# A change to a kernel

A Trainium2 kernel in raw Bass. Each change is traced through the code before it is run; then its result is given, and at the end why.

## The inputs

From the reference program:

~~~python
D_MODEL = 1024
BATCH = 1
SEQ = 512
DEPTH = 2
ATT_HEADS = 8
ATT_KV_GROUPS = 2
ATT_HPG = ATT_HEADS // ATT_KV_GROUPS
HEAD_DIM = 64
D_ATT = ATT_HEADS * HEAD_DIM
D_KV = ATT_KV_GROUPS * HEAD_DIM
N_BRANCH = 3
CMP_LEN = 32
CMP_STRIDE = 16
CMP_HIDDEN = 256
SLC_BLOCK = 64
SLC_TOPN = 16
WINDOW = 512
Q_BLOCK = 128
SEL_FORCE = 1.0e4
REL_BUCKETS = 32
REL_MAX_DIST = 128
GMLP_GROUPS = 4
GMLP_GROUP_DIM = 64
D_GMLP = GMLP_GROUPS * GMLP_GROUP_DIM
GMLP_CHUNK = 128
SSM_HEADS = 4
SSM_HEAD_DIM = 64
D_SSM = SSM_HEADS * SSM_HEAD_DIM
SSM_GROUPS = 2
SSM_STATE = 128
SSM_CONV = 4
SSM_CHUNK = 256
D_XBC = D_SSM + 2 * SSM_GROUPS * SSM_STATE
D_MIX = D_ATT + D_GMLP + D_SSM
D_ATT_IN = D_ATT + 6 * D_KV + ATT_HEADS * N_BRANCH
D_GMLP_IN = 2 * D_GMLP
D_SSM_IN = D_SSM + D_XBC + SSM_HEADS
D_IN = D_ATT_IN + D_GMLP_IN + D_SSM_IN
D_FF = 2816
N_SUB = 3
ALPHA = (2 * DEPTH) ** 0.25
BETA = (8 * DEPTH) ** -0.25
LN_EPS = 1e-5
_first_inputs = first_inputs
D_MIX_2 = D_MODEL
def setup_inputs(seed=0):
    out = dict(first_inputs(seed))
    for name, value in second_inputs(seed + 1).items():
        if name != "x":
            out[name + "_2"] = value
    return out
def setup_inputs(seed=0):
    import zlib
    import numpy as np
    out = dict(_drawn_inputs(seed))
    spreads = {}
    factors = {'dn_norm_g_2': 5.558, 'sc_norm_g_2': 3.063, 'norm2_g_2': 2.956, 'final_norm_g_2': 2.863}
    for name, (base, spread) in spreads.items():
        noise = np.random.default_rng([zlib.crc32(name.encode()), seed]).standard_normal(out[name].shape)
        drawn = base * np.exp(spread * noise) if base else spread * noise
        out[name] = __import__('jax').numpy.asarray(drawn.astype(out[name].dtype))
    for name, factor in factors.items():
        out[name] = (out[name] * factor).astype(out[name].dtype)
    return out
~~~

## The kernel

This version passes the check below. Parts that the changes do not touch are left out, as marked.

~~~python
import math
from collections import namedtuple
from contextlib import ExitStack, contextmanager
import numpy as np
import concourse.bass as bass
from concourse import mybir
F32 = mybir.dt.float32
F32R = mybir.dt.float32r
ALU = mybir.AluOpType
ACT = mybir.ActivationFunctionType
AX = mybir.AxisListType
P = 128
T = 512
TT = T // P
D = 1024
DT = D // P
F = 2816
FT = F // P
DEPTH = 2
ALPHA = (2 * DEPTH) ** 0.25
LN_EPS = 1e-5
RMS_EPS = 1e-6
HEADS, GROUPS, HD = 8, 2, 64
HPG = HEADS // GROUPS
KV = GROUPS * HD
N_BRANCH = 3
CMP_LEN, CMP_STRIDE, CMP_HID = 32, 16, 256
N_CMP = (T - CMP_LEN) // CMP_STRIDE + 1
BUCKETS, MAX_DIST = 32, 128
# ... lines 30 to 36 left out
D_SSM, SH, SG, NSTATE, SCONV = 256, 4, 2, 128, 4
# ... lines 38 to 44 left out
DH, DHD, DCONV = 4, 128, 4
# ... lines 46 to 74 left out
class Ahead:
    def __init__(self, nc, tag, load, slots=2):
        self.landed = [nc.alloc_semaphore(f"{tag}_ahead{s}") for s in range(slots)]
        self.load = lambda sp: load(sp, self.landed)
@contextmanager
def stage(nc, name, signals, ahead=None):
    names = signals.split()
    sems = [nc.alloc_semaphore(f"{name}_{s}") for s in names]
    with nc.Block(name) as block:
        yield block, namedtuple("Signals", names)(*sems)
    nc.clear_and_free_semaphores(sems + (ahead.landed if ahead else []))
    nc.all_engine_barrier()
def const(nc, value, name):
# ... lines 88 to 95 stand in the diff
    pe.matmul(out, sh, ml, start=False, stop=False, skip_group_check=True)
    return pe.matmul(out, sl, mh, start=False, stop=last, skip_group_check=True)
def low_part(dve, low, value, high):
    return dve.tensor_tensor(low, value, high.bitcast(F32), ALU.subtract)
def chain(engine, sem):
    done = [0]
    def link(instruction):
        done[0] += 1
        instruction.then_inc(sem, 1)
# ... lines 105 to 119 stand in the diff
            with nc.allow_non_contiguous_dma(reason="one vector as columns"):
                sp.dma_start(M.ccol[:], I.c[0].rearrange("(k p) -> p k", p=P)).then_inc(S.c_landed, 16)
            sp.dma_start(M.ident[:], const(nc, np.eye(P), "c_ident")).then_inc(S.consts, 16)
            sp.dma_start(M.ones[:], const(nc, np.ones((P, P)), "c_ones")).then_inc(S.consts, 16)
            for i in range(TT):
                sp.dma_start(M.xr[:, i, :], I.x[0, i * P:(i + 1) * P, :]).then_inc(S.x_landed, 16)
            for l in range(DEPTH):
                sp.dma_start(vectors[0:72, l, :], I.ada_b[l].rearrange("(r n) -> r n", n=P)).then_inc(S.vectors_landed, 16)
                sp.dma_start(vectors[72:96, l, :], I.ln_g[l].rearrange("s (d n) -> (s d) n", n=P)).then_inc(S.vectors_landed, 16)
                sp.dma_start(vectors[96:120, l, :], I.ln_b[l].rearrange("s (d n) -> (s d) n", n=P)).then_inc(S.vectors_landed, 16)
# ... lines 130 to 140 stand in the diff
                for k in (0, 4):
                    pool.dma_start(ada[:, n, k:k + 4], I.ada_w[0].rearrange("(k p) n -> p k n", p=P)[:, k:k + 4, T * c:T * (c + 1)]
                                   ).then_inc(ada_landed[2 * n + k // 4], 16)
        @block.tensor
        def _(pe):
            pe.wait_ge(S.consts, 32)
            pe.wait_ge(S.x_landed, 16 * TT)
            for d in range(DT):
                if d >= 4:
                    pe.wait_ge(S.copied, d - 3)
# ... lines 151 to 153 left out
            pe.wait_ge(S.vectors_landed, 16 * 3 * DEPTH)
            for l in range(DEPTH):
                mm = pe.transpose(M.ps[:, 6, P * l:P * l + 120], vectors[0:120, l, :], M.ident[0:120, 0:120])
            mm.then_inc(S.vectors_turned, 1)
            def ada_column(n):
                c = order[n]
                pe.wait_ge(S.ada_partial, n + 1)
# ... lines 161 to 175 stand in the diff
            act.wait_ge(S.c_landed, 16)
            act.activation(M.ccol[:], M.ccol[:], ACT.Silu).then_inc(S.c_ready, 1)
# ... lines 178 to 186 stand in the diff
            dve.wait_ge(S.c_ready, 1)
            link = chain(dve, S.mod_chain)
            def ada_chunk(n):
# ... lines 190 to 192 left out
                dve.tensor_scalar(part[:, n % 2, :], ada[:, n, 0, :], M.ccol[:, 0:1], None, ALU.mult).then_inc(S.ada_mac, 1)
                for k in range(1, DT):
# ... lines 195 to 197 left out
                    dve.scalar_tensor_tensor(out=part[:, n % 2, :], in0=ada[:, n, k, :], scalar=M.ccol[:, k:k + 1],
                                             in1=part[:, n % 2, :], op0=ALU.mult, op1=ALU.add
                                             ).then_inc(S.ada_mac if k < DT - 1 else S.ada_partial, 1)
            def columns(n):
# ... lines 202 to 207 left out
            def value(d):
                if d >= 4:
                    dve.wait_ge(S.h_ready, d - 3)
                dve.wait_ge(S.copied, d + 1)
                dve.tensor_scalar(h[:, d % 4, :], xT[:, d, :], mod[:, DT + d:DT + d + 1], mod[:, d:d + 1],
                                  ALU.mult, ALU.add).then_inc(S.h_value, 1)
            def low(d):
                dve.wait_ge(S.h_high, d + 1)
                low_part(dve, M.h_low[:, d, :], h[:, d % 4, :], M.h_high[:, d, :]).then_inc(S.h_ready, 1)
            ada_chunk(0)
            dve.wait_ge(S.vectors_turned, 1)
            dve.tensor_copy(M.columns[:], M.ps[:, 6, 0:DEPTH * P].rearrange("p (l n) -> p l n", l=DEPTH)[:, :, 0:120]
                            ).then_inc(S.vectors_copied, 1)
# ... lines 221 to 229 stand in the diff
            ada_chunk(2)
            columns(2)
            for d in range(4):
                low(d)
            ada_chunk(3)
            columns(3)
# ... lines 236 to 242 left out
class Ada:
    def __init__(self, M, I, columns, finished):
        self.columns, self.finished = columns, finished
        self.M, self.I, self.pieces = M, I, len(columns) * (DT // ADA_K)
# ... lines 247 to 264 left out
    def columns_pe(self, pe, S, chunk):
        l, c = self.columns[chunk]
        pe.wait_ge(S.ada_mac, DT * (chunk + 1))
        for q in range(T // P):
            mm = pe.matmul(self.M.ps[:, 7, 4 * c + q:4 * c + q + 1], self.part[:, chunk % 2, q * P:(q + 1) * P],
                           self.M.ones[:, 0:1], start=True, stop=True)
        mm.then_inc(S.ada_column, 1)
# ... lines 272 to 277 left out
    def finish_dve(self, dve, S):
        M = self.M
        link = chain(dve, S.mod_chain)
        dve.wait_ge(S.ada_column, len(self.columns))
        for part, l, s, at in self.places()[0]:
            shift, scale, gate = (M.ps[:, 7, 24 * s + 8 * w:24 * s + 8 * (w + 1)] for w in range(3))
            bias = [M.columns[:, l, 24 * s + 8 * w:24 * s + 8 * (w + 1)] for w in range(3)]
            first, second = M.mod[:, at:at + 8], M.mod[:, at + 8:at + 16]
# ... lines 286 to 299 left out
    def turn_pe(self, pe, S):
        n = self.places()[1]
        pe.wait_ge(S.mod_ready, 1)
        pe.transpose(self.M.ps[0:n, 6, 0:P], self.M.mod[:, 0:n], self.M.ident[:]).then_inc(S.mod_turned, 1)
# ... lines 304 to 307 left out
    def store(self, sp, S):
        sp.wait_ge(S.mod_copied, 1)
        for part, l, s, at in self.places()[0]:
            w, n = (slice(0, 2), 16) if part == "shift" else (slice(2, 3), 8)
            sp.dma_start(self.M.mod_dram[l, s, w].rearrange("w (d n) -> (w d) n", n=P),
                         self.M.mod_rows[at:at + n, :]).then_inc(S.mod_stored, 16)
        sp.wait_ge(S.mod_stored, 16 * len(self.finished))
# ... lines 315 to 321 stand in the diff
        sb = tensors(nc, memory, tag + "_")
        self.nc, self.M, self.I, self.boundary = nc, M, I, boundary
        self.rows = w_down.rearrange("(f p) n -> f p n", p=P)
        self.n = self.rows.shape[0]
        self.raw, self.high, self.low = raw, rows_high, rows_low
        self.raws = len(raw)
        if boundary.kind in ("ln", "ln_rms"):
            self.gate = sb("gate", D)
        self.vec = [sb(f"vec{n}", D) for n in range({"ln": 2, "ln_rms": 3, "rms": 1, "final": 1}[boundary.kind])]
    def landed(self, f):
        return self.rows_landed[f % self.raws]
    def load_vectors(self, sp, S):
        M, I, b = self.M, self.I, self.boundary
        row = lambda ap: ap.partition_broadcast(P)
        if b.kind in ("ln", "ln_rms"):
            sp.dma_start(self.gate[:], row(M.mod_dram[b.layer, b.sub, 2])).then_inc(S.gate_landed, 16)
# ... lines 338 to 344 left out
        for vec, src in zip(self.vec, sources):
            sp.dma_start(vec[:], row(src)).then_inc(S.vec_landed, 16)
    def load_rows(self, sp, S, f):
        if f >= self.raws:
            sp.wait_ge(S.rows_split, f - self.raws + 1)
        sp.dma_start(self.raw[f % self.raws], self.rows[f]).then_inc(self.landed(f), 16)
    def scale_dve(self, dve, S, f):
        if self.boundary.kind in ("ln", "ln_rms"):
# ... lines 353 to 358 left out
        if self.boundary.kind in ("ln", "ln_rms"):
# ... lines 360 to 367 left out
    def products(self, pe, i, f, act_parts):
# ... lines 369 to 372 left out
            cols = slice(c * T, (c + 1) * T)
            mm = product(pe, self.M.ps[:, 2 * i + c, :], (high[:, tokens], low[:, tokens]),
                         (self.high[s][:, cols], self.low[s][:, cols]), f == 0, f == self.n - 1)
# ... lines 376 to 391 stand in the diff
        pe.wait_ge(S.h_ready, i + 1)
        for d in range(DT):
# ... lines 394 to 419 stand in the diff
        act.copy(M.h_high[:, :, i * P:(i + 1) * P], M.ps[:, 2 * i:2 * i + 2, :].rearrange("p c (d n) -> p (c d) n", n=P)
                 ).then_inc(S.h_high, 1)
    def low_norm(self, dve, S, i):
        M = self.M
        tokens = slice(i * P, (i + 1) * P)
# ... lines 425 to 477 stand in the diff
            sp.dma_start(self.boundary.out[0, i * P:(i + 1) * P, :], self.ht[:, i, :]).then_inc(S.out_landed, 16)
        sp.wait_ge(S.out_landed, 16 * TT)
RESIDUAL_SIGNALS = " res_landed residual"
class Residual:
    def __init__(self, nc, memory, tag, M, I, layer, sub):
        sb = tensors(nc, memory, tag + "_")
        self.M, self.I, self.layer, self.sub = M, I, layer, sub
# ... lines 485 to 488 left out
    def tile_dve(self, dve, S, i):
        x, M = self.M.xr[:, i, :], self.M
        dve.wait_ge(S.res_landed, 32)
        dve.tensor_scalar(x, x, M.nmean[:, i:i + 1], M.rstd[:, i:i + 1], ALU.add, ALU.mult).then_inc(S.residual, 1)
        dve.wait_ge(S.residual, 3 * i + 1)
# ... lines 494 to 512 stand in the diff
        down = Down(nc, memory, tag, M, I, boundary, w_down, [rows[:, s, :] for s in range(3)], row_slots(w_high), row_slots(w_low))
        down.rows_landed = [S.rows0_landed, S.rows1_landed, S.rows2_landed]
        down.ht = hid[:, 0:2 * TT, :].rearrange("p (i c) n -> p i (c n)", i=TT)
        res = Residual(nc, memory, tag, M, I, *residual) if residual else None
        if ada:
            ada.slots = rows[:, 0:2].rearrange("p s (k n) -> p s k n", k=ADA_K)
            ada.part = sb("ada_part", 2, T)
# ... lines 520 to 522 left out
        def _(sp):
# ... lines 524 to 536 left out
            if ahead is not None:
                sp.wait_ge(S.wide_split, FT - 1)
# ... lines 539 to 543 left out
        if ada:
            @block.gpsimd
            def _(pool):
                for n in range(ada.pieces):
                    if n >= 2:
                        pool.wait_ge(S.ada_mac, ADA_K * (n - 1))
                    ada.load(pool, S, n)
        ada_last = FT - 7
        ada_at = [f * ada.pieces // ada_last for f in range(ada_last + 1)] if ada else None
        ada_chunks = lambda f: [c for c in range(len(ada.columns)) if ada_at[f - 1] < 4 * (c + 1) <= ada_at[f]]
        @block.tensor
        def _(pe):
            for f in range(FT):
# ... lines 557 to 562 stand in the diff
                    for k in range(DT):
                        pe.wait_ge(S.first_split, k + 1)
                        for which in range(2):
                            mm = product(pe, bank(which), (high[:, which, k], low[:, which, k]),
                                         (M.h_high[:, k, :], M.h_low[:, k, :]), k == 0, k == DT - 1)
                else:
                    pe.wait_ge(S.wide_split, f)
                    for which in range(2):
                        for k in range(DT):
# ... lines 572 to 580 stand in the diff
            for i in (2, 3, 0, 1):
                if i == 0:
                    pe.wait_ge(S.hidden_done, FT)
                mm = down.products(pe, i, 0, (hid_high[:, 0], hid_low[:, 0]))
            mm.then_inc(S.down_done, 1)
            for f in range(1, FT - down.SLOTS):
# ... lines 587 to 592 left out
        def _(act):
            def split(f):
# ... lines 595 to 597 left out
                act.copy(w_high[:, f % 2], M.raw[:, f % 2]).then_inc(S.wide_high, 1)
            def silu(f):
# ... lines 600 to 602 left out
                act.activation(sil[:, f % 2, :], M.ps[:, 2 * (f % 2), :], ACT.Silu).then_inc(S.silu_done, 1)
            def split_rows(f):
                if f == 0:
                    act.wait_ge(S.projected, FT - 1)
                if f == 2:
                    act.wait_ge(S.projected, FT)
                down.high_act(act, S, f)
                act.copy(hid_high[:, f % 4], hid[:, f, :]).then_inc(S.rows_high, 1)
# ... lines 611 to 622 left out
            act.wait_ge(S.hidden_done, FT)
            for f in range(2, FT):
                split_rows(f)
            down.norm_act(act, S)
        @block.vector
        def _(dve):
            def split(f):
# ... lines 630 to 635 stand in the diff
                if f == 0:
                    dve.wait_ge(S.projected, FT - 1)
                dve.wait_ge(S.rows_high, f + 1)
                down.low_dve(dve, S, f)
                low_part(dve, hid_low[:, f % 4], hid[:, f, :], hid_high[:, f % 4]).then_inc(S.rows_split, 1)
            def ada_pieces(f):
                if ada and 1 <= f <= ada_last:
# ... lines 643 to 679 left out
class Chunks:
    WIDTH = 256
    def __init__(self, nc, memory, tag, M, pieces, landed):
        self.M, self.pieces, self.landed = M, pieces, landed
# ... lines 684 to 697 left out
    def first_high(self, act, S):
        act.wait_ge(self.landed[0], self.landings[0])
        cols = slice(0, self.width[0])
        for k in range(DT):
            act.copy(self.high[:, 0, k, cols], self.raw[:, 0, k, cols]).then_inc(S.first_high, 1)
# ... lines 703 to 707 left out
    def round_high(self, act, S, c):
        act.wait_ge(self.landed[c % 2], self.landings[c])
        cols = slice(0, self.width[c])
        act.copy(self.high[:, c % 2, :, cols], self.raw[:, c % 2, :, cols]).then_inc(S.w_high, 1)
# ... lines 712 to 717 left out
def project(nc, M, I, tag, chunks, tiles, others=(), mine=None, ahead=None, dve_steps=None, act_steps=None, residual=None):
# ... lines 719 to 850 left out
def mixer1_local(nc, M, A, I, l, mine, ahead):
    with stage(nc, f"local_{l}", "half_used pos_added pre_ready hidden h_turned h_copied keys_ready taps_padded conv_acc conv_done "
# ... lines 853 to 922 left out
        def _(dve):
# ... lines 924 to 972 left out
            for j in range(2):
                dve.wait_ge(S.half_used, 2 * (j + 1))
                bias = A.cmp_b[0:N_CMP, CMP_HID * j:CMP_HID * (j + 1)]
# ... lines 976 to 991 left out
def mixer1_compressed(nc, M, A):
    with stage(nc, f"cmp_{A.layer}", "bias_init bias_c scores chain shifted probs normed turned turned_copied pv mixed") as (block, S):
        @block.tensor
        def _(pe):
# ... lines 996 to 1008 left out
            for i in range(TT):
                if i >= 2:
                    pe.wait_ge(S.mixed, i - 1)
                for h in range(HEADS):
                    rows = slice(HD * (h // HPG), HD * (h // HPG + 1))
# ... lines 1014 to 1025 left out
        def _(dve):
# ... lines 1027 to 1036 left out
            def probabilities(i):
                s, d = A.score_c[:, i], A.denom_c[:, i, :]
                dve.wait_ge(S.scores, i + 1)
                for g in range(GROUPS):
                    heads = slice(HPG * g, HPG * (g + 1))
# ... lines 1042 to 1073 left out
def mixer1_attention(nc, M, A):
    units = [(i, h) for i in range(TT) for h in range(HEADS)]
    N = len(units)
    with stage(nc, f"attn_{A.layer}", "scores score_biased shifted probs turned slc_copied "
# ... lines 1078 to 1082 left out
        def _(pe):
            def scores(u):
                i, h = units[u]
                g, a = h // HPG, h % HPG
                rows, keys = slice(HD * g, HD * (g + 1)), (i + 1) * P
# ... lines 1088 to 1127 left out
        def _(act):
            def exps(u):
# ... lines 1130 to 1134 left out
                for b in range(2):
                    ins = act.activation(A.probs[:, u % 2, b, 0:keys], A.score[:, u % 2, b, 0:keys], ACT.Exp,
                                         bias=A.shift[:, u % 2, b:b + 1], accum_out=A.sums[:, u % 4, b:b + 1])
                ins.then_inc(S.probs, 1)
            def copy(u):
                i, h = units[u]
                act.wait_ge(S.turned, u + 1)
                if u >= 2:
                    act.wait_ge(S.pv, u - 1)
                act.copy(A.turned[:, u % 2, 0, 0:(i + 1) * P], M.ps[:, 6, 0:(i + 1) * P]).then_inc(S.slc_copied, 1)
# ... lines 1145 to 1150 left out
        def _(dve):
# ... lines 1152 to 1165 left out
            def copy(u):
                i, h = units[u]
                dve.wait_ge(S.turned, u + 1)
                if u >= 2:
                    dve.wait_ge(S.pv, u - 1)
                dve.tensor_copy(A.turned[:, u % 2, 1, 0:(i + 1) * P], M.ps[:, 7, 0:(i + 1) * P]).then_inc(S.win_copied, 1)
# ... lines 1172 to 1196 left out
def mixer1_ssd(nc, M, A):
    hpg = SH // SG
    with stage(nc, f"ssd_{A.layer}", "x_turned x_copied sums_col col_copied sums_row cb diff decay weighted "
# ... lines 1200 to 1255 left out
        def _(dve):
# ... lines 1257 to 1288 left out
            heads = lambda ap: ap.rearrange("p i (h d) -> p i h d", h=SH)
# ... lines 1290 to 1315 left out
def mix_out(nc, M, I, tag, mix, turned, w_out, boundary, mine, ahead):
# ... lines 1317 to 1319 left out
    with ExitStack() as memory, stage(nc, tag, signals, mine) as (block, S):
        sb, sr = tensors(nc, memory, tag + "_"), rounded(nc, memory, tag + "_")
# ... lines 1322 to 1324 left out
        down.rows_landed, down.ht = mine.landed, sb("ht", TT, D)
        tokens = lambda i: slice(i * P, (i + 1) * P)
        bank = lambda i: M.ps[:, 2 * i:2 * i + 2, :].rearrange("p c (d n) -> p (c d) n", n=P)[:, 0:n_mix, :]
# ... lines 1328 to 1353 left out
        def _(act):
            def rows(f):
# ... lines 1356 to 1367 left out
        def _(dve):
            def rows(f):
# ... lines 1370 to 1388 left out
def mixer1(nc, M, I, l, mine, ahead):
    with ExitStack() as outer:
# ... lines 1391 to 1394 left out
        with ExitStack() as memory:
            sb = tensors(nc, memory, f"a{l}_")
            M.bias = sb("bias", HEADS, T)
# ... lines 1398 to 1407 left out
            with ExitStack() as inner:
# ... lines 1409 to 1411 left out
                flat = A.mix[:].rearrange("p i n -> p (i n)")
# ... lines 1413 to 1459 left out
def mixer2_project(nc, M, A, I, l, mine, ahead):
    cols = lambda a, n: slice(a, a + n)
    def copy(engine, dst):
        return lambda e, ps, i: (e.copy if engine == "act" else e.tensor_copy)(dst, ps)
    def rows(first, tile_dst):
# ... lines 1465 to 1518 left out
def mixer2_norms(nc, M, A):
    with stage(nc, f"norms2_{A.layer}", "square_ready square_used summed root_ready inverse_ready spread scaled act_chain dve_chain "
# ... lines 1521 to 1563 left out
        def _(dve):
# ... lines 1565 to 1576 left out
            def scale(g):
# ... lines 1578 to 1607 left out
def mixer2_delta(nc, M, A):
    with stage(nc, f"delta_{A.layer}", "sums chain gains gain_exp g_rows diff decay rows_exp q_scaled kk qk "
# ... lines 1610 to 1613 left out
        heads = lambda ap: ap.rearrange("p (h c) -> p h c", h=DH)
# ... lines 1615 to 1727 left out
        def _(dve):
# ... lines 1729 to 1736 left out
            for i in range(TT):
                D, LT = A.D[:, i], A.LT[:, i]
# ... lines 1739 to 1804 left out
            dve.tensor_scalar(A.root[:], A.root[:], 1.0 / DHD, RMS_EPS, ALU.mult, ALU.add).then_inc(S.root_in, 1)
            link(dve.tensor_tensor(o, o, A.silz[:].rearrange("p i (h d) -> p (i h) d", h=DH), ALU.mult))
            link(dve.tensor_tensor(o, o, A.norm_g[:].unsqueeze(1).to_broadcast([P, TT * DH, DHD]), ALU.mult))
            dve.wait_ge(S.root_ready, 1)
# ... lines 1809 to 1814 left out
        sb = tensors(nc, outer, f"b{l}_")
# ... lines 1816 to 1834 left out
                A.D, A.LT, A.T1 = sb("D", TT, DW), sb("LT", TT, DW), sb("T1", TT, DW)
                A.qk, A.kdec, A.kbg, A.vb = sb("qk", TT, DW), sb("kdec", TT, DW), sb("kbg", TT, DW), sb("vb", TT, DW)
                A.rows, A.state, A.v_new = sb("rows", DW), sb("state", DW), sb("v_new", DW)
# ... lines 1838 to 1841 left out
def program(nc, I, out):
    with ExitStack() as memory:
        sb, sr = tensors(nc, memory, "m_"), rounded(nc, memory, "m_")
        M = Memory()
        M.xr = sb("xr", TT, D)
        M.h_high, M.h_low = sr("h_high", DT, T), sr("h_low", DT, T)
        M.ident, M.tri, M.ones = sb("ident", P), sb("tri", T + 3 * P), sb("ones", P)
        M.raw = sb("raw", 2, 2 * D)
        M.stat, M.nmean, M.rstd = sb("stat", 16), sb("nmean", TT), sb("rstd", 2 * TT)
        M.ps = memory.enter_context(nc.psum_tensor("m_ps", [P, 8, T], F32))
        wide = lambda tag, l, n: ffn_ahead(nc, M, f"{tag}_{l}", I.ffn_w1[l, n], I.ffn_w3[l, n])
        wide2 = lambda l: ffn_ahead(nc, M, f"ffn3_{l}", I.ffn_w_gate_2[l], I.ffn_w_up_2[l])
        with ExitStack() as inner:
            sb = tensors(nc, inner, "m_")
            M.ccol, M.columns, M.mod, M.mod_rows = sb("ccol", DT), sb("columns", DEPTH, 120), sb("mod", 72), sb("mod_rows", P)
            M.tape_dram = nc.dram_tensor("bias_tape", [HEADS, P, T + P], F32, kind="Internal").ap()
# ... lines 1858 to 1871 stand in the diff
                    after = ffn_first = wide("ffn0", 1, 0)
                    boundary = Boundary("ln", l, 2)
                    ada = Ada(M, I, [(0, 16), (0, 17)] + [(1, c) for c in range(6)],
                              [("gate", 0, 2), ("shift", 1, 0), ("gate", 1, 0)])
                else:
                    after = chunks_ahead(nc, M, "proj2_0", mixer2_chunks(I.w_in_2[0]))
# ... lines 1878 to 1884 stand in the diff
        for l in range(DEPTH):
            last = l == DEPTH - 1
            ffn_last = wide2(l)
            mixer2(nc, M, I, l, after, ffn_last)
            if last:
                after, boundary = None, Boundary("final", gain=I.final_norm_g_2, out=out)
# ... lines 1891 to 1897 stand in the diff
          "dn_a_log_2", "dn_dt_bias_2", "dn_norm_g_2", "sc_conv_w_2", "sc_norm_g_2", "w_out_2", "norm2_g_2",
          "ffn_w_gate_2", "ffn_w_up_2", "ffn_w_down_2", "final_norm_g_2"]
def kernel(**inputs):
# ... lines 1901 to 1911 left out
~~~

## The check

Each version is built for the chip and then run in the instruction-level simulator with its race detector on. The run must end, and the outputs must be finite and agree with the reference within bounds. A version can fail by a data race, a semaphore race, a deadlock, NaN or inf, wrong values, a read of memory that it has not written, or a refusal by the build. The simulator fills memory that was never written with NaN and refuses most reads of bytes that still belong to an earlier tile.

## Change 1, to the kernel above

~~~diff
--- before.py
+++ after.py
@@ -88,8 +88,12 @@
     return nc.inline_tensor(np.ascontiguousarray(value, np.float32), name=name).ap()
 def tensors(nc, memory, prefix):
     return lambda name, *shape: memory.enter_context(nc.sbuf_tensor(prefix + name, [P, *shape], F32))
-def rounded(nc, memory, prefix):
-    return lambda name, *shape: memory.enter_context(nc.sbuf_tensor(prefix + name, [P, *shape], F32R))
+PITCH = 256
+def rounded(nc, memory, prefix, shift=0):
+    if shift:
+        memory.enter_context(nc.sbuf_tensor(prefix + "pad", [P, shift // 4], F32, align_bytes=PITCH))
+    return lambda name, *shape: memory.enter_context(
+        nc.sbuf_tensor(prefix + name, [P, *shape], F32R, align_bytes=32 if shift else PITCH))
 def product(pe, out, stationary, moving, first, last):
     (sh, sl), (mh, ml) = stationary, moving
     pe.matmul(out, sh, mh, start=first, stop=False, skip_group_check=True)
@@ -105,15 +109,17 @@
         engine.wait_ge(sem, done[0])
         return instruction
     return link
-def setup(nc, M, I, ahead):
+def setup(nc, M, I, ahead, hid):
     order = [2, 0, 3, 1]
     with stage(nc, "setup", "consts tri_landed onehot x_landed rel_landed mask_row turned copied tape_ready tape_copied "
-               "tape_stored c_landed c_ready vectors_landed vectors_turned vectors_copied "
+               "c_landed c_ready vectors_landed vectors_turned vectors_copied "
                "ada0 ada1 ada2 ada3 ada4 ada5 ada6 ada7 ada_mac ada_partial ada_column mod_chain mod_ready h_value h_high h_ready") as (block, S), ExitStack() as memory:
         sb = tensors(nc, memory, "s_")
-        onehot, tape, relx, vectors = sb("onehot", T + P), sb("tape", T + P), sb("relx", HEADS), sb("vectors", DEPTH, P)
+        onehot, relx, vectors = sb("onehot", T + P), sb("relx", HEADS), sb("vectors", DEPTH, P)
+        flat = hid[:].rearrange("p f n -> p (f n)")
+        tape = flat[:, KEPT * T:KEPT * T + HEADS * (T + P)].rearrange("p (h n) -> p h n", h=HEADS)
         ada, part = sb("ada_chunks", 4, DT, T), sb("ada_part", 2, T)
-        xT, h, mod = sb("xT", DT, T), sb("h", 4, T), sb("mod", 2 * DT)
+        xT, h, mod = hid[:, 0:DT, :], sb("h", 4, T), sb("mod", 2 * DT)
         ada_landed = [S.ada0, S.ada1, S.ada2, S.ada3, S.ada4, S.ada5, S.ada6, S.ada7]
         @block.sync
         def _(sp):
@@ -130,11 +136,11 @@
             sp.dma_start(onehot[0:BUCKETS + 1, :], const(nc, rel_bucket_onehot(), "c_bucket")).then_inc(S.onehot, 16)
             sp.dma_start(relx[0:BUCKETS, :], I.rel_bias).then_inc(S.rel_landed, 16)
             sp.dma_start(M.tri[:], const(nc, triangle(), "c_tri")).then_inc(S.tri_landed, 16)
-            sp.wait_ge(S.tape_copied, 2)
-            sp.dma_start(M.tape_dram, tape[0:HEADS, :].unsqueeze(1).to_broadcast([HEADS, P, T + P])).then_inc(S.tape_stored, 16)
+            sp.wait_ge(S.ada_partial, 2)
             ahead.load(sp)
+            sp.wait_ge(S.tape_copied, 2 * HEADS)
+            sp.dma_start(M.tape_dram.rearrange("h p n -> p h n"), tape).then_inc(M.tape_stored, 16)
             sp.wait_ge(S.tri_landed, 16)
-            sp.wait_ge(S.tape_stored, 16)
         @block.gpsimd
         def _(pool):
             for n, c in enumerate(order):
@@ -161,15 +167,20 @@
                 for q in range(T // P):
                     mm = pe.matmul(M.ps[:, 7, 4 * c + q:4 * c + q + 1], part[:, n % 2, q * P:(q + 1) * P], M.ones[:, 0:1], start=True, stop=True)
                 mm.then_inc(S.ada_column, 1)
+            def tape_rows(h):
+                row = relx[0:BUCKETS + 1, h:h + 1].to_broadcast([BUCKETS + 1, P])
+                if h >= 2:
+                    pe.wait_ge(S.tape_copied, 2 * (h - 1))
+                pe.matmul(M.ps[:, 4 + h % 2, :], row, onehot[0:BUCKETS + 1, 0:T], start=True, stop=True).then_inc(S.tape_ready, 1)
+                pe.matmul(M.ps[:, 6, P * (2 + h % 2):P * (3 + h % 2)], row, onehot[0:BUCKETS + 1, T:T + P],
+                          start=True, stop=True).then_inc(S.tape_ready, 1)
             ada_column(0)
             pe.wait_ge(S.onehot, 16)
             pe.wait_ge(S.rel_landed, 16)
             pe.wait_ge(S.mask_row, 1)
-            pe.matmul(M.ps[0:HEADS, 4, :], relx[0:BUCKETS + 1, :], onehot[0:BUCKETS + 1, 0:T],
-                      start=True, stop=True).then_inc(S.tape_ready, 1)
-            pe.matmul(M.ps[0:HEADS, 5, 0:P], relx[0:BUCKETS + 1, :], onehot[0:BUCKETS + 1, T:T + P],
-                      start=True, stop=True).then_inc(S.tape_ready, 1)
             for n in range(1, 4):
+                for h in range(3 * n - 3, min(3 * n, HEADS)):
+                    tape_rows(h)
                 ada_column(n)
         @block.scalar
         def _(act):
@@ -178,9 +189,19 @@
             for d in range(DT):
                 act.wait_ge(S.turned, d + 1)
                 act.copy(xT[:, d, :], M.ps[:, d % 4, :]).then_inc(S.copied, 1)
-            for d in range(DT):
-                act.wait_ge(S.h_value, d + 1)
-                act.copy(M.h_high[:, d, :], h[:, d % 4, :]).then_inc(S.h_high, 1)
+            def tape_copies(heads):
+                for h in heads:
+                    act.wait_ge(S.tape_ready, 2 * h + 2)
+                    act.copy(tape[:, h, 0:T], M.ps[:, 4 + h % 2, :]).then_inc(S.tape_copied, 1)
+                    act.copy(tape[:, h, T:], M.ps[:, 6, P * (2 + h % 2):P * (3 + h % 2)]).then_inc(S.tape_copied, 1)
+            def high_values(features):
+                for d in features:
+                    act.wait_ge(S.h_value, d + 1)
+                    act.copy(M.h_high[:, d, :], h[:, d % 4, :]).then_inc(S.h_high, 1)
+            tape_copies(range(3))
+            high_values(range(4))
+            tape_copies(range(3, HEADS))
+            high_values(range(4, DT))
         @block.vector
         def _(dve):
             dve.memset(relx[BUCKETS:BUCKETS + 1, :], MASKED).then_inc(S.mask_row, 1)
@@ -221,9 +242,6 @@
             dve.wait_ge(S.vectors_copied, 1)
             columns(0)
             ada_chunk(1)
-            dve.wait_ge(S.tape_ready, 2)
-            dve.tensor_copy(tape[0:HEADS, 0:T], M.ps[0:HEADS, 4, :]).then_inc(S.tape_copied, 1)
-            dve.tensor_copy(tape[0:HEADS, T:T + P], M.ps[0:HEADS, 5, 0:P]).then_inc(S.tape_copied, 1)
             columns(1)
             for d in range(4):
                 value(d)
@@ -315,7 +333,7 @@
 Boundary = namedtuple("Boundary", "kind layer sub gain out", defaults=(None,) * 4)
 DOWN_SIGNALS = (" gate_landed vec_landed rows_scaled rows_high rows_split down_done "
                 "y_ready z_ready mean_ready square_ready shifted var_ready root_ready rstd_ready value_ready h_ready turned h_high "
-                "h_low x_chain out_landed")
+                "h_low x_chain shift_ready hat_ready out_landed")
 class Down:
     SLOTS = 4
     def __init__(self, nc, memory, tag, M, I, boundary, w_down, raw, rows_high, rows_low):
@@ -376,16 +394,17 @@
         return mm
     def last_pe(self, pe, S, parts):
         first = self.n - self.SLOTS
+        twice = self.boundary.kind == "ln_rms"
         for i in range(TT):
             for f in range(first, self.n):
                 if i == 0:
                     pe.wait_ge(S.rows_split, f + 1)
                 mm = self.products(pe, i, f, parts(f))
-                if f == first and i >= 2:
+                if f == first and i >= 2 and not twice:
                     self.turn_pe(pe, S, i - 2)
             mm.then_inc(S.y_ready, 1)
-        self.turn_pe(pe, S, TT - 2)
-        self.turn_pe(pe, S, TT - 1)
+        for i in range(0 if twice else TT - 2, TT):
+            self.turn_pe(pe, S, i)
     def turn_pe(self, pe, S, i):
         if self.boundary.kind == "final":
             return
@@ -394,26 +413,52 @@
             mm = pe.transpose(self.M.ps[:, 2 * i + d // 4, (d % 4) * P:(d % 4 + 1) * P],
                               self.ht[:, i, d * P:(d + 1) * P], self.M.ident[:])
         mm.then_inc(S.turned, 1)
+    def square_act(self, act, S, i, column, bias=None):
+        M = self.M
+        junk = M.ps[:, 2 * i:2 * i + 2, :].rearrange("p c n -> p (c n)")
+        if bias is None:
+            act.activation(junk, M.xr[:, i, :], ACT.Square, accum_out=M.stat[:, column:column + 1]).then_inc(S.square_ready, 1)
+        else:
+            act.activation(junk, M.xr[:, i, :], ACT.Square, bias=bias, accum_out=M.stat[:, column:column + 1]).then_inc(S.square_ready, 1)
+    def root_act(self, act, S, column, n):
+        stat = self.M.stat[:, column:column + 1]
+        act.wait_ge(S.var_ready, n + 1)
+        act.activation(stat, stat, ACT.Sqrt).then_inc(S.root_ready, 1)
     def norm_act(self, act, S):
         M, kind = self.M, self.boundary.kind
-        rounds = 2 if kind == "ln_rms" else 1
+        if kind == "ln_rms":
+            return self.twice_act(act, S)
         for i in range(TT):
-            junk = M.ps[:, 2 * i:2 * i + 2, :].rearrange("p c n -> p (c n)")
-            for r in range(rounds):
-                n = rounds * i + r
-                stat = M.stat[:, 8 * r + i:8 * r + i + 1]
-                if kind.startswith("ln") and r == 0:
-                    act.wait_ge(S.mean_ready, i + 1)
-                    act.activation(junk, M.xr[:, i, :], ACT.Square, bias=M.nmean[:, i:i + 1], accum_out=stat).then_inc(S.square_ready, 1)
-                else:
-                    act.wait_ge(S.x_chain if r else S.z_ready, 3 * (i + 1) if r else i + 1)
-                    act.activation(junk, M.xr[:, i, :], ACT.Square, accum_out=stat).then_inc(S.square_ready, 1)
-                act.wait_ge(S.var_ready, n + 1)
-                act.activation(stat, stat, ACT.Sqrt).then_inc(S.root_ready, 1)
+            if kind == "ln":
+                act.wait_ge(S.mean_ready, i + 1)
+                self.square_act(act, S, i, i, M.nmean[:, i:i + 1])
+            else:
+                act.wait_ge(S.z_ready, i + 1)
+                self.square_act(act, S, i, i)
+            self.root_act(act, S, i, i)
             if i and kind != "final":
                 self.high_norm(act, S, i - 1)
         if kind != "final":
             self.high_norm(act, S, TT - 1)
+    def twice_act(self, act, S):
+        M = self.M
+        for i in range(TT + 1):
+            if i < TT:
+                act.wait_ge(S.mean_ready, i + 1)
+                self.square_act(act, S, i, i, M.nmean[:, i:i + 1])
+            if i:
+                act.wait_ge(S.x_chain, 2 * i)
+                self.square_act(act, S, i - 1, 8 + i - 1)
+            if i < TT:
+                self.root_act(act, S, i, 2 * i - 1 if i else 0)
+                act.wait_ge(S.shift_ready, i + 1)
+                act.activation(M.xr[:, i, :], M.xr[:, i, :], ACT.Identity, scale=M.rstd[:, i:i + 1], bias=M.nmean[:, i:i + 1]
+                               ).then_inc(S.hat_ready, 1)
+            if i:
+                self.root_act(act, S, 8 + i - 1, 2 * i if i < TT else 2 * TT - 1)
+            if i >= 2:
+                self.high_norm(act, S, i - 2)
+        self.high_norm(act, S, TT - 1)
     def high_norm(self, act, S, i):
         M = self.M
         act.wait_ge(S.turned, i + 1)
@@ -425,53 +470,77 @@
         dve.wait_ge(S.h_high, i + 1)
         low_part(dve, M.h_low[:, :, tokens], M.ps[:, 2 * i:2 * i + 2, :].rearrange("p c (d n) -> p (c d) n", n=P),
                  M.h_high[:, :, tokens]).then_inc(S.h_low, 1)
+    def var_dve(self, dve, S, column, n, eps):
+        stat = self.M.stat[:, column:column + 1]
+        dve.wait_ge(S.square_ready, n + 1)
+        dve.tensor_scalar(stat, stat, 1.0 / D, eps, ALU.mult, ALU.add).then_inc(S.var_ready, 1)
+    def rstd_dve(self, dve, S, column, rstd, n):
+        dve.wait_ge(S.root_ready, n + 1)
+        dve.reciprocal(rstd, self.M.stat[:, column:column + 1]).then_inc(S.rstd_ready, 1)
+        dve.wait_ge(S.rstd_ready, n + 1)
+    def mean_dve(self, dve, S, i):
+        M = self.M
+        y, x = M.ps[:, 2 * i:2 * i + 2, :].rearrange("p c n -> p (c n)"), M.xr[:, i, :]
+        dve.wait_ge(S.y_ready, i + 1)
+        dve.tensor_tensor_reduce(x, y, x, 1.0, 0.0, ALU.add, ALU.add, M.stat[:, 4 + i:5 + i]).then_inc(S.z_ready, 1)
+        dve.wait_ge(S.z_ready, i + 1)
+        dve.tensor_scalar(M.nmean[:, i:i + 1], M.stat[:, 4 + i:5 + i], -1.0 / D, None, ALU.mult).then_inc(S.mean_ready, 1)
+        dve.wait_ge(S.mean_ready, i + 1)
     def norm_dve(self, dve, S):
         M, kind = self.M, self.boundary.kind
-        rounds = 2 if kind == "ln_rms" else 1
         dve.wait_ge(S.vec_landed, 16 * len(self.vec))
+        if kind == "ln_rms":
+            return self.twice_dve(dve, S)
         for i in range(TT):
             y = M.ps[:, 2 * i:2 * i + 2, :].rearrange("p c n -> p (c n)")
-            x, ht, nmean = M.xr[:, i, :], self.ht[:, i, :], M.nmean[:, i:i + 1]
-            dve.wait_ge(S.y_ready, i + 1)
-            if kind.startswith("ln"):
-                dve.tensor_tensor_reduce(x, y, x, 1.0, 0.0, ALU.add, ALU.add, M.stat[:, 4 + i:5 + i]).then_inc(S.z_ready, 1)
-                dve.wait_ge(S.z_ready, i + 1)
-                dve.tensor_scalar(nmean, M.stat[:, 4 + i:5 + i], -1.0 / D, None, ALU.mult).then_inc(S.mean_ready, 1)
-                dve.wait_ge(S.mean_ready, i + 1)
-                if kind == "ln":
-                    dve.scalar_tensor_tensor(out=ht, in0=x, scalar=nmean, in1=self.vec[0][:], op0=ALU.add, op1=ALU.mult
-                                             ).then_inc(S.shifted, 1)
+            x, ht, nmean, rstd = M.xr[:, i, :], self.ht[:, i, :], M.nmean[:, i:i + 1], M.rstd[:, i:i + 1]
+            if kind == "ln":
+                self.mean_dve(dve, S, i)
+                dve.scalar_tensor_tensor(out=ht, in0=x, scalar=nmean, in1=self.vec[0][:], op0=ALU.add, op1=ALU.mult
+                                         ).then_inc(S.shifted, 1)
             else:
+                dve.wait_ge(S.y_ready, i + 1)
                 dve.tensor_tensor(x, y, x, ALU.add).then_inc(S.z_ready, 1)
                 dve.wait_ge(S.z_ready, i + 1)
-            for r in range(rounds):
-                n = rounds * i + r
-                stat = M.stat[:, 8 * r + i:8 * r + i + 1]
-                eps = LN_EPS / ALPHA ** 2 if kind.startswith("ln") and r == 0 else RMS_EPS
-                rstd = M.rstd[:, i:i + 1] if r == 0 else M.rstd[:, 4 + i:5 + i]
-                dve.wait_ge(S.square_ready, n + 1)
-                dve.tensor_scalar(stat, stat, 1.0 / D, eps, ALU.mult, ALU.add).then_inc(S.var_ready, 1)
-                dve.wait_ge(S.root_ready, n + 1)
-                dve.reciprocal(rstd, stat).then_inc(S.rstd_ready, 1)
-                dve.wait_ge(S.rstd_ready, n + 1)
-                if kind == "ln_rms" and r == 0:
-                    dve.tensor_scalar(x, x, nmean, rstd, ALU.add, ALU.mult).then_inc(S.x_chain, 1)
-                    dve.wait_ge(S.x_chain, 3 * i + 1)
-                    dve.tensor_tensor(x, x, self.vec[0][:], ALU.mult).then_inc(S.x_chain, 1)
-                    dve.wait_ge(S.x_chain, 3 * i + 2)
-                    dve.tensor_tensor(x, x, self.vec[1][:], ALU.add).then_inc(S.x_chain, 1)
-                    dve.wait_ge(S.x_chain, 3 * i + 3)
+            self.var_dve(dve, S, i, i, LN_EPS / ALPHA ** 2 if kind == "ln" else RMS_EPS)
+            self.rstd_dve(dve, S, i, rstd, i)
             if kind == "ln":
                 dve.wait_ge(S.shifted, i + 1)
                 dve.scalar_tensor_tensor(out=ht, in0=ht, scalar=rstd, in1=self.vec[1][:], op0=ALU.mult, op1=ALU.add
                                          ).then_inc(S.h_ready, 1)
             else:
-                dve.scalar_tensor_tensor(out=ht, in0=x, scalar=rstd, in1=self.vec[-1][:], op0=ALU.mult, op1=ALU.mult
+                dve.scalar_tensor_tensor(out=ht, in0=x, scalar=rstd, in1=self.vec[0][:], op0=ALU.mult, op1=ALU.mult
                                          ).then_inc(S.h_ready, 1)
             if i and kind != "final":
                 self.low_norm(dve, S, i - 1)
         if kind != "final":
             self.low_norm(dve, S, TT - 1)
+    def twice_dve(self, dve, S):
+        M = self.M
+        for i in range(TT + 1):
+            if i < TT:
+                self.mean_dve(dve, S, i)
+            if i:
+                x = M.xr[:, i - 1, :]
+                dve.wait_ge(S.hat_ready, i)
+                dve.tensor_tensor(x, x, self.vec[0][:], ALU.mult).then_inc(S.x_chain, 1)
+                dve.wait_ge(S.x_chain, 2 * i - 1)
+                dve.tensor_tensor(x, x, self.vec[1][:], ALU.add).then_inc(S.x_chain, 1)
+                dve.wait_ge(S.x_chain, 2 * i)
+            if i < TT:
+                n = 2 * i - 1 if i else 0
+                self.var_dve(dve, S, i, n, LN_EPS / ALPHA ** 2)
+                self.rstd_dve(dve, S, i, M.rstd[:, i:i + 1], n)
+                dve.tensor_tensor(M.nmean[:, i:i + 1], M.nmean[:, i:i + 1], M.rstd[:, i:i + 1], ALU.mult).then_inc(S.shift_ready, 1)
+            if i:
+                n = 2 * i if i < TT else 2 * TT - 1
+                self.var_dve(dve, S, 8 + i - 1, n, RMS_EPS)
+                self.rstd_dve(dve, S, 8 + i - 1, M.rstd[:, TT + i - 1:TT + i], n)
+                dve.scalar_tensor_tensor(out=self.ht[:, i - 1, :], in0=M.xr[:, i - 1, :], scalar=M.rstd[:, TT + i - 1:TT + i],
+                                         in1=self.vec[2][:], op0=ALU.mult, op1=ALU.mult).then_inc(S.h_ready, 1)
+            if i >= 2:
+                self.low_norm(dve, S, i - 2)
+        self.low_norm(dve, S, TT - 1)
     def store_sp(self, sp, S):
         for i in range(TT):
             sp.wait_ge(S.h_ready, i + 1)
@@ -494,19 +563,22 @@
         dve.tensor_tensor(x, x, self.g[:], ALU.mult).then_inc(S.residual, 1)
         dve.wait_ge(S.residual, 3 * i + 2)
         dve.tensor_tensor(x, x, self.b[:], ALU.add).then_inc(S.residual, 1)
+KEPT = 12
 def ffn_load(sp, M, landed, w_gate, w_up, s, n):
     for which, w in enumerate((w_gate, w_up)):
         raw = M.raw[:, s, which * D:(which + 1) * D].rearrange("p (k n) -> p k n", k=DT)
         sp.dma_start(raw, w.rearrange("(k p) f -> p k f", p=P)[:, :, n * P:(n + 1) * P]).then_inc(landed[s], 16)
 def ffn_ahead(nc, M, tag, w_gate, w_up):
     return Ahead(nc, tag, lambda sp, landed: [ffn_load(sp, M, landed, w_gate, w_up, s, s) for s in range(2)])
-def ffn(nc, M, I, tag, w_gate, w_up, w_down, boundary, mine, ahead=None, ada=None, residual=None):
+def ffn(nc, M, I, tag, w_gate, w_up, w_down, boundary, mine, ahead=None, ada=None, residual=None, hid=None, shift=0):
     signals = ("wide_high wide_split projected silu_done hidden_done "
                "first_high first_split rows0_landed rows1_landed rows2_landed")
     signals += DOWN_SIGNALS + (ADA_SIGNALS if ada else "") + (RESIDUAL_SIGNALS if residual else "")
     with ExitStack() as memory, stage(nc, tag, signals, mine) as (block, S):
-        sb, sr = tensors(nc, memory, tag + "_"), rounded(nc, memory, tag + "_")
-        hid, sil, rows = sb("hid", FT, T), sb("sil", 2, T), sb("rows", 3, D)
+        sb, sr = tensors(nc, memory, tag + "_"), rounded(nc, memory, tag + "_", shift)
+        kept = hid is not None
+        hid = hid if kept else sb("hid", FT, T)
+        sil, rows = sb("sil", 2, T), sb("rows", 3, D)
         w_high, w_low = sr("w_high", 2, 2 * D), sr("w_low", 2, 2 * D)
         hid_high, hid_low = sr("hid_high", 4, T), sr("hid_low", 4, T)
         row_slots = lambda w: [w[:, s // 2, (s % 2) * D:(s % 2 + 1) * D] for s in range(4)]
@@ -557,6 +629,9 @@
                 s = f % 2
                 high, low = view(w_high, s), view(w_low, s)
                 bank = lambda which: M.ps[:, 2 * s + which, :]
+                if ada and 1 <= f - 1 <= ada_last:
+                    for c in ada_chunks(f - 1):
+                        ada.columns_pe(pe, S, c)
                 if f >= 2:
                     pe.wait_ge(S.hidden_done, f - 1)
                 if f == 0:
@@ -572,9 +647,6 @@
                             mm = product(pe, bank(which), (high[:, which, k], low[:, which, k]),
                                          (M.h_high[:, k, :], M.h_low[:, k, :]), k == 0, k == DT - 1)
                 mm.then_inc(S.projected, 1)
-                if ada and 1 <= f <= ada_last:
-                    for c in ada_chunks(f):
-                        ada.columns_pe(pe, S, c)
                 if ada and f == ada_last + 2:
                     ada.turn_pe(pe, S)
             pe.wait_ge(S.rows_split, 1)
@@ -630,6 +702,8 @@
                 dve.wait_ge(S.wide_high, f)
                 low_part(dve, w_low[:, f % 2], M.raw[:, f % 2], w_high[:, f % 2]).then_inc(S.wide_split, 1)
             def hidden(f):
+                if kept and f == KEPT:
+                    dve.wait_ge(M.tape_stored, 16)
                 dve.wait_ge(S.silu_done, f + 1)
                 dve.tensor_tensor(hid[:, f, :], sil[:, f % 2, :], M.ps[:, 2 * (f % 2) + 1, :], ALU.mult).then_inc(S.hidden_done, 1)
             def low_rows(f):
@@ -1858,14 +1932,20 @@
             M.bias_dram = bass.AP(tensor=M.tape_dram.tensor, offset=0, ap=[[T + P - 1, P], [P * (T + P), HEADS], [1, T]])
             M.mod_dram = nc.dram_tensor("modulation", [DEPTH, 3, 3, D], F32, kind="Internal").ap()
             ffn_first = wide("ffn0", 0, 0)
-            setup(nc, M, I, ffn_first)
+            M.tape_stored = nc.alloc_semaphore("tape_stored")
+            first_memory = ExitStack()
+            hid = tensors(nc, first_memory, "m_")("hid", FT, T)
+            setup(nc, M, I, ffn_first, hid)
             for l in range(DEPTH):
                 first = l == 0
                 columns = [(l, c) for c in range(4 if first else 6, 16)]
                 finished = ([("gate", 0, 0)] if first else []) + [("shift", l, 1), ("gate", l, 1), ("shift", l, 2)]
                 project_ahead = chunks_ahead(nc, M, f"proj1_{l}", mixer1_chunks(I.w_in[l]))
                 ffn(nc, M, I, f"ffn0_{l}", I.ffn_w1[l, 0], I.ffn_w3[l, 0], I.ffn_w2[l, 0], Boundary("ln", l, 0),
-                    ffn_first, project_ahead, ada=Ada(M, I, columns, finished), residual=None if first else (l - 1, 2))
+                    ffn_first, project_ahead, ada=Ada(M, I, columns, finished), residual=None if first else (l - 1, 2),
+                    hid=hid if first else None, shift=0 if first else 32)
+                if first:
+                    first_memory.close()
                 ffn_second = wide("ffn2", l, 1)
                 mixer1(nc, M, I, l, project_ahead, ffn_second)
                 if first:
@@ -1878,7 +1958,7 @@
                     boundary = Boundary("ln_rms", l, 2, I.norm1_g_2[0])
                     ada = Ada(M, I, [(1, 16), (1, 17)], [("gate", 1, 2)])
                 ffn(nc, M, I, f"ffn2_{l}", I.ffn_w1[l, 1], I.ffn_w3[l, 1], I.ffn_w2[l, 1], boundary, ffn_second, after,
-                    ada=ada, residual=(l, 1))
+                    ada=ada, residual=(l, 1), shift=64 if first else 192)
         sb = tensors(nc, memory, "m_")
         M.sum_sel, M.spread_sel = sb("sum_sel", 7 * 32), sb("spread_sel", 4, P)
         M.levels, M.mask_neg = sb("levels", LEVELS, P), sb("mask_neg", P)
@@ -1891,7 +1971,8 @@
             else:
                 after = chunks_ahead(nc, M, f"proj2_{l + 1}", mixer2_chunks(I.w_in_2[l + 1]))
                 boundary = Boundary("rms", gain=I.norm1_g_2[l + 1])
-            ffn(nc, M, I, f"ffn3_{l}", I.ffn_w_gate_2[l], I.ffn_w_up_2[l], I.ffn_w_down_2[l], boundary, ffn_last, after)
+            ffn(nc, M, I, f"ffn3_{l}", I.ffn_w_gate_2[l], I.ffn_w_up_2[l], I.ffn_w_down_2[l], boundary, ffn_last, after,
+                shift=96 if last else 16)
 _NAMES = ["x", "c", "rel_bias", "ada_w", "ada_b", "ln_g", "ln_b", "ffn_w1", "ffn_w3", "ffn_w2", "w_in", "w_out",
           "cmp_pe", "cmp_w1", "cmp_b1", "cmp_w2", "gmlp_ln_g", "gmlp_ln_b", "gmlp_ws", "gmlp_bs", "ssm_conv_w",
           "ssm_conv_b", "ssm_dt_bias", "ssm_a_log", "ssm_d", "ssm_norm_g", "norm1_g_2", "w_in_2", "dn_conv_w_2",
~~~

### Trace

1. Hunks in order.
 - `rounded` gains a 256-byte pitch and an optional pad.
 - `setup` takes `hid`. `tape` moves to flat elements 6144 onward of `hid`, shaped [P,8,640], and `xT` becomes `hid[:,0:8]`. `tape_stored` leaves the stage signals.
 - SP waits on `ada_partial`, loads ahead, then stores the tape.
 - PE gains `tape_rows(h)` (bank 4 or 5, plus bank 6 columns 256..511). ACT gains the tape copies and DVE loses them.
 - `DOWN_SIGNALS` gains two names. `last_pe`, `norm_act` and `norm_dve` are split, with a new pipelined `twice_*` path for `ln_rms`.
 - `ffn` takes `hid` and `shift`. The `columns_pe` call moves, and `hidden` waits on `M.tape_stored` at f=12.
 - `program` allocates the semaphore and the shared `hid`.

2. Does the tape fit in `hid`? KEPT*T = 6144 and HEADS*(T+P) = 5120, which ends at 11264 = 22*512, exactly FT*T. `xT` uses 0..4095, so the two are disjoint.

3. Is the tape content right? The stationary operand is `relx[0:33, h:h+1].to_broadcast([33, P])`, and the moving operand is `onehot[0:33, ...]`. Output row m is the sum over k of relx[k,h]*onehot[k,n], the same for every m. The old DMA broadcast one row per head over P. The new store `M.tape_dram.rearrange("h p n -> p h n")` writes [P,8,640] from [P,8,640], so DRAM ends up the same. Row 32 comes from the memset behind `mask_row`, which PE still waits for. Outputs are 512 and 128 fp32, each within one bank.

4. Tape counters.
 - `tape_ready` gets two per head, and ACT waits 2h+2: 2 for h=0, 10 for h=4, 16 for h=7.
 - PE for h>=2 waits `tape_copied` 2(h-1). For h=2 that is 2, both copies of head 0, whose slots it reuses. For h=7 it is 12, covering heads 0..5.
 - SP waits 16 = 2*8. One engine increments each semaphore, in order.

5. Is there a cycle in setup?
 - PE runs column 0, heads 0,1,2, column 1, heads 3,4,5, column 2, heads 6,7, column 3.
 - ACT runs the x copies, heads 0..2, high 0..3, heads 3..7, high 4..7.
 - High 0..3 needs `value(0..3)`, which follows `columns(1)`, hence column 1. Column 1 follows only heads 0..2, and those need `tape_copied` 2.
 - Head 5 waits 8, that is head 3 copied. ACT reaches that after high 0..3, which is already enabled.
 - `value(4)` needs `h_ready` 1 from `low(0)`, which needs only `h_high` 1. No cycle.
 - SP's wait for `ada_partial` 2 depends on DVE and gpsimd loads only.

6. Bank 6. The vector transposes occupy columns 0..247, read by DVE in `dve.tensor_copy(M.columns[:], M.ps[:, 6, ...])`. PE's head 0 writes columns 256..383 without waiting for `vectors_copied`. Likewise PE's head 1 writes 384..511 while ACT may still read head 0's 256..383: the wait in `tape_rows` begins at h=2.
 The bytes are disjoint, so no byte race exists. The Trainium skill's PSUM page says that two engines on one bank and quadrant collide at any address.
 How close are they in time? PE must first run a 512-column fp32 matmul into bank 5, during which ACT's bank 4 copy (about 0.57 µs) and its short bank 6 copy run. DVE's short copy likewise starts with PE's column matmuls and bank 4 product. Overlap is possible but not forced. `start=True` clears only bits, and nothing accumulates in bank 6 here. This stays an open hazard, at bank granularity only.

7. Does the store outlive the stage safely? `M.tape_stored` is outside the cleared semaphores. In ffn0_0, `hidden(f)` writes `hid[:, f]`; f=0..11 touch elements below 6144, and at f=12 `dve.wait_ge(M.tape_stored, 16)` precedes the overwrite. `down.ht` uses rows 0..7. The later DRAM readers sit behind this wait and the stage barrier. Closed. `first_memory.close()` follows that ffn, whose own stack is already gone.

8. `columns_pe` moved from the end of iteration f to the top of f+1. Only `turn_pe` at f = ada_last+2 = 17 lies between, while the last columns belong to f=15 and are issued at the top of 16. PE program order is unchanged and no count shifts.

9. `twice` counts. ACT squares: s(0)=1, s(1)=2, s'(0)=3, s(2)=4, s'(1)=5, s(3)=6, s'(2)=7, s'(3)=8.
 - DVE waits n+1: i=0 gives n=0. i=1 gives n=1 and n=2. i=3 gives n=5 and n=6. i=4 gives n=7. Each matches.
 - Root and reciprocal follow the same numbering on both engines.
 - `x_chain` yields 2i-1 and 2i for tile i-1, and ACT waits 2i before the second square.

10. `twice` values. `nmean` becomes nmean*rstd after `rstd_ready`, and the old value's ACT reader finished before `square_ready`. Identity computes x*rstd + nmean*rstd, equal to (x+nmean)*rstd. ACT waits `shift_ready` i+1, and DVE waits `hat_ready` i for tile i-1. `M.rstd[:, TT+i-1]` peaks at column 7 of 8, and `stat` at 11 of 16. No residual in the printed calls follows `ln_rms`, so the changed `nmean` is harmless.

11. Does the `twice` path deadlock? PE finishes all products, then turns 0..3. `turn_pe(0)` needs `h_ready` 1, given in DVE's i=1. ACT `high_norm(0)` at i=2 needs `turned` 1, and DVE `low_norm(0)` follows it. At i=4 come tile 2, then tile 3. The transposes into banks 2i, 2i+1 follow `h_ready`, which is after the last junk write there. Closed.

12. Other kinds: `ln` keeps mean, shifted, var, rstd, `h_ready`; `rms` and `final` have one vector, so `vec[0]` equals the old `vec[-1]`. Closed.

13. Space.
 - Outer tensors printed: 16384+32768+512+3584+512+16384+64+32+32 (with 32-byte padding), then 32+960+288+512, giving 72064.
 - Largest ffn (`ln_rms`, residual, ada): 45056+4096+12288+32768+16384+4096+4096+12288, plus two residual vectors (8192, in the left-out lines), gives 139264.
 - The pad aligns to a multiple of 256 and, with 192 bytes, reaches about 72,500. The total is about 211,800 against about 212,800, leaving about 1,000.
 - Setup: 72064+45056+81504 = 198624. Both fit. Mixer totals cannot be formed.

14. Weighing. Counts, byte ranges and lifetimes close. The riskiest new byte access, the tape store in flight over `hid`, is closed by `dve.wait_ge(M.tape_stored, 16)`. What remains is unordered sharing of bank 6 on disjoint columns, which would surface as a bank conflict only if accesses are judged per bank or overlap in time. The forecast leans to a pass with that reservation.

Verdict before the run: it passes the check (chance of passing: 66 in 100).

### Result

The version failed with a data race.

~~~text
PsumBankConflict: PSUM bank conflict (core 0): PE WRITE(m_ps) and the earlier DVE READ(m_ps) both use PSUM bank 6, partitions 0-31, and nothing orders them: the earlier instruction is DVE instruction #10 and engine PE is only synchronized with DVE instructions through #9.
Prior Instruction I-255 : DVE TensorCopy wait:S[setup_vectors_turned]>=1 out=[dt.float32@m_columns_set:[[240, 128], [1, 240]]] in=[dt.float32@m_ps_set+3072:[[4096, 128], [128, 2], [1, 120]]]  update:S[setup_vectors_copied]++1
Current Instruction I-137 :  PE Matmult out=[dt.float32@m_ps_set+3328:[[4096, 128], [1, 128]]] in=[dt.float32@s_onehot_set+512:[[640, 33], [1, 128]], dt.float32@s_relx_set:[[8, 33], [0, 128]]] start_tensor_calc=True stop_tensor_calc=True tile_size=(64, 128) tile_position=(0, 0)  update:S[setup_tape_ready]++1
~~~

## Trying a fix

Step 6 found it: I-255 is DVE's `M.columns` copy; I-137, at 3328 = 6*512+256, is head 0's tail in `tape_rows`. Head 1's tail against ACT is the same slip. Tails in banks 0 and 1, after `copied` 8, separate both pairs and keep two slots.

~~~diff
--- before.py
+++ after.py
@@ -173,5 +173,5 @@
                     pe.wait_ge(S.tape_copied, 2 * (h - 1))
                 pe.matmul(M.ps[:, 4 + h % 2, :], row, onehot[0:BUCKETS + 1, 0:T], start=True, stop=True).then_inc(S.tape_ready, 1)
-                pe.matmul(M.ps[:, 6, P * (2 + h % 2):P * (3 + h % 2)], row, onehot[0:BUCKETS + 1, T:T + P],
+                pe.matmul(M.ps[:, h % 2, 0:P], row, onehot[0:BUCKETS + 1, T:T + P],
                           start=True, stop=True).then_inc(S.tape_ready, 1)
             ada_column(0)
@@ -179,4 +179,5 @@
             pe.wait_ge(S.rel_landed, 16)
             pe.wait_ge(S.mask_row, 1)
+            pe.wait_ge(S.copied, DT)
             for n in range(1, 4):
                 for h in range(3 * n - 3, min(3 * n, HEADS)):
@@ -194,5 +195,5 @@
                     act.wait_ge(S.tape_ready, 2 * h + 2)
                     act.copy(tape[:, h, 0:T], M.ps[:, 4 + h % 2, :]).then_inc(S.tape_copied, 1)
-                    act.copy(tape[:, h, T:], M.ps[:, 6, P * (2 + h % 2):P * (3 + h % 2)]).then_inc(S.tape_copied, 1)
+                    act.copy(tape[:, h, T:], M.ps[:, h % 2, 0:P]).then_inc(S.tape_copied, 1)
             def high_values(features):
                 for d in features:
~~~

ACT's eight x copies precede its tape copies and need, besides the `c` load that SP issues first, only `turned`, so PE's new wait adds no cycle and frees banks 0 to 3. Head h then uses banks 4 + h % 2 and h % 2, and the existing wait for 2(h-1) covers both copies of head h-2. Bank 6 keeps only the vectors. No count or space total changes. A fault in the later stages, which the stopped run may not have reached, is the remaining risk. Chance of passing: 83 in 100.

The patched version passed the check.

The run confirms that the patched version, which was not run on a chip, passes the whole check. The patch cures the fault: the tails leave bank 6 to the vectors, neighbouring heads' tails alternate between banks 0 and 1, and `copied` orders the first of them after the x copies. It gives up tape products that could start before the eighth x copy. The pair of head 1's tail and ACT's read was mended too, but no run tested that part alone.

## Why change 1 failed

The rule is on the Trainium skill's PSUM page: two engines that access one bank and quadrant at the same time collide, whatever the address. Before the change, the tape products had banks 4 and 5, apart from the vectors.

A chip could be harmed: the page measures collisions on disjoint columns, with wrong data in the colliding read. Nothing orders the two accesses, though overlap depends on timing (not run).

The trace in hindsight. Step 6 reached the exact pair: "PE's head 0 writes columns 256..383 without waiting for `vectors_copied`", and it cited the rule that a different address does not help. It then leaned on timing, "Overlap is possible but not forced", and called it a hazard "at bank granularity only". Step 14 treated per-bank judging as an open question. An intervening matmul into bank 4 is a delay on PE, not an order with DVE. PE's wait for `ada_partial` 1 covers DVE's memset and the eight instructions of `ada_chunk(0)`, nine in all, and the vector copy is the tenth, so the missing order was provable.

Step 6's second pair, PE's head 1 write against ACT's read of head 0 in bank 6, was also unordered. The pair recurs for every later head, since the `tape_copied` wait from h = 2 on covers only heads up to h - 2, not ACT's read of head h - 1. The patched version does not have these pairs: neighbouring heads alternate between banks 0 and 1.

The semaphore counts of steps 4 and 9 recount correctly.

Step 5 reaches the right conclusion with two false reasons. It says that SP's wait for `ada_partial` 2 "depends on DVE and gpsimd loads only", but `ada_chunk(1)` follows DVE's wait for `vectors_turned`, which needs PE, and PE's x transposes need ACT's copies. It says that `low(0)` "needs only `h_high` 1", but in DVE's order `low(0)` also follows `columns(2)`, hence PE's heads 3 to 5. There is still no cycle: SP issues the loads that PE and ACT need before its wait, and heads 3 to 5 need no tape copy beyond head 3, which ACT reaches after high 0..3.

To carry over. When a change moves an access, such as a matmul output, into free columns of a PSUM bank, list every other engine's access to that bank and quadrant and find the semaphore wait, the chain of waits or the all-engine barrier that orders each pair. Disjoint columns or a likely delay do not close it.
